# A change to a kernel

A Trainium2 kernel in Tile. Each change is traced through the code before it is run; then its result is given, and at the end why.

## The inputs

From the reference program:

~~~python
D_MODEL = 1024
BATCH = 1
SEQ = 2048
DEPTH = 1
CHUNK = 64
N_LEFT_CHUNKS = 8
HEAD_DIM = 64
D_ATT = 3 * D_MODEL // 8
D_RET = 3 * D_MODEL // 8
D_CONV = D_MODEL - D_ATT - D_RET
D_MIX = D_ATT + D_CONV + D_RET
H_ATT = D_ATT // HEAD_DIM
H_RET = D_RET // HEAD_DIM
CONV_K = 31
REL_CLIP = 128
D_FF = 4 * D_MODEL
D_PLE = 256
ROPE_THETA = 10000.0
EPS = 1e-6
SPLIT_SIZES = [D_ATT, D_ATT, D_ATT, 2 * D_CONV, D_RET, D_RET, D_RET, D_RET]
D_IN = sum(SPLIT_SIZES)
kernel_name = "hymba_style_chunk_causal_hybrid_trunk"
_first_inputs = setup_inputs
_narrow_inputs = setup_inputs
~~~

The reference program's inputs, by name, type and shape:

~~~text
x: float32 [1, 2048, 1024]
p: float32 [1, 1, 2048, 256]
norm_mix_g: float32 [1, 1024]
w_in: float32 [1, 1024, 3200]
qn_g: float32 [1, 64]
kn_g: float32 [1, 64]
rel_bias: float32 [1, 6, 257]
conv_w: float32 [1, 31, 256]
conv_b: float32 [1, 256]
conv_ln_g: float32 [1, 256]
conv_ln_b: float32 [1, 256]
conv_pw_w: float32 [1, 256, 256]
conv_pw_b: float32 [1, 256]
ret_gn_g: float32 [1, 384]
w_o: float32 [1, 1024, 1024]
norm_ffn_g: float32 [1, 1024]
w1: float32 [1, 1024, 4096]
w2: float32 [1, 4096, 1024]
norm_ple_g: float32 [1, 1024]
w_pg: float32 [1, 1024, 1024]
w_ple: float32 [1, 256, 1024]
~~~

## The kernel

This version passes the check below.

~~~python
import math
from contextlib import ExitStack
import numpy as np
import concourse.bass as bass
import concourse.tile as tile
from concourse import mybir
from concourse.masks import make_identity
from concourse._compat import with_exitstack
F32 = mybir.dt.float32
F32R = mybir.dt.float32r
AF = mybir.ActivationFunctionType
ALU = mybir.AluOpType
AX = mybir.AxisListType
P = 128
D = 1024
S = 2048
T = 512
NB = S // T
NT = T // P
KT = D // P
HD = 64
NH = 6
NPAIR = NH // 2
NTAP = 31
DC = 256
DFF = 4096
EPS = 1e-6
UNIT = 1024
HALF = 512
AHEAD = 2500
LATE = -1000
AT, RT = (2, 4, 6), (3, 5, 7)
WOA = [(j, k) for ks in ((0, 1, 2, 3), (4, 5)) for j in range(2) for k in ks] + [(j, k) for j in range(2, KT) for k in range(6)]
@with_exitstack
def trunk(ctx, tc, a, out):
    nc = tc.nc
    V, A, G = nc.vector, nc.scalar, nc.gpsimd
    clk, posn = [0.0], [0.0]
    class PE:
        @staticmethod
        def matmul(o, x, y, start, stop):
            n = y.shape[-1]
            if y.dtype == F32R:
                clk[0] += max(n, 240) / 2200.0 * x.shape[0] / P
            else:
                clk[0] += max(4 * n * x.shape[-1] / P, 240) / 2200.0
            tc.keep_in_program_order(nc.tensor.matmul(o, x, y, start=start, stop=stop))
        @staticmethod
        def transpose(o, x, i):
            clk[0] += 240 / 2200.0
            tc.keep_in_program_order(nc.tensor.transpose(o, x, i))
    cpool = ctx.enter_context(tc.tile_pool(name="const", bufs=1))
    sp = ctx.enter_context(tc.tile_pool(name="sp", bufs=1))
    dram = ctx.enter_context(tc.tile_pool(name="dram", bufs=1, space=bass.MemoryType.DRAM))
    kept, seen = {}, {}
    ps = ctx.enter_context(tc.tile_pool(name="ps", bufs=1, space=bass.MemoryType.PSUM))
    def ctile(name, shape, src=None, dt=F32):
        t = cpool.tile(shape, dt, tag=name, name=name)
        if src is not None:
            nc.sync.dma_start(t, src)
        return t
    def stile(tag, bufs, shape, name=None, dt=F32):
        return sp.tile(list(shape), dt, tag=tag, name=name or tag, bufs=bufs)
    def rawt(name):
        return stile("raw", 2, [P, UNIT], name)
    def big(name, slot):
        return stile(f"big{slot}", 1, [P, 8, T], name, F32R)
    def anat(name):
        return stile("anat", 5, [P, 256], name)
    def rnat(name):
        return stile("rnat", 4, [P, 512], name)
    def etmp(name):
        return stile("et", 4, [P, 256], name)
    def tmp(name, n):
        return stile("t", 4, [P, n], name)
    def kv(name, shape=(P, 512), dt=F32):
        return stile("kv", 17, shape, name, dt)
    def cv(name, dt=F32, n=T):
        return stile("cv", 5, [P, n], name, dt)
    cnt = [0]
    def accb():
        return ps.tile([P, 512], F32, tag="acc", name="acc", bufs=2)
    def sb2(name):
        return ps.tile([P, 1024], F32, tag="s", name=name, bufs=2)
    def wide():
        cnt[0] += 1
        return accb() if cnt[0] % 4 < 2 else sb2("w")[:, :512]
    def rbank(name):
        return ps.tile([P, 512], F32, tag="r", name=name, bufs=1)
    def pob(name):
        return ps.tile([P, T], F32, tag="po", name=name, bufs=1)
    def f(t):
        return t.bitcast(F32)
    def wtile():
        return stile("w", 6, [P, 2, 2, HALF], "w", F32R)
    def wsplit(w, x, n, eng):
        A.activation(w[:, 0, :n], x, AF.Copy)
        eng.tensor_tensor(w[:, 1, :n], x, f(w[:, 0, :n]), ALU.subtract)
    def wstage(key, u, n=HALF):
        d = kept[key] = dram.tile([P, 2, 2, n], F32, tag="k_" + key, name="k_" + key)
        nc.sync.dma_start(d, f(u)[:, :, :, :n])
    def wunit(name, i, n=HALF):
        key = name + "_".join(map(str, i))
        seen[key] = seen.get(key, 0) + 1
        with tc.high_priority(offset=AHEAD):
            u = wtile()
            if key in kept:
                nc.sync.dma_start(f(u)[:, :, :, :n], kept[key])
            else:
                raw = rawt("raw")
                nc.sync.dma_start(raw[:, : 2 * n], a[name][i])
                for c in range(2):
                    wsplit(u[:, c], raw[:, c * n : c * n + n], n, V)
        if key not in kept and seen[key] == (2 if name == "w2" or key in ("wc0", "wc1") else 1):
            wstage(key, u, n)
        return [u[:, 0], u[:, 1]]
    def wnat(name, p, n=HALF):
        ws = [w for i in range(4) for w in wunit(name, (p, i), n)]
        return lambda k: (ws[k][:, 0, :n], ws[k][:, 1, :n])
    def wstat(name, i):
        return blocks(wunit(name, (i,)))
    def blocks(ws):
        return lambda k: tuple(ws[k // 4][:, i, (k % 4) * P : (k % 4) * P + P] for i in range(2))
    def cost(n):
        return 3 * n / 2400.0
    def stream(name, *i):
        got = {}
        def blk(n):
            if n // 8 not in got:
                got.clear()
                got[n // 8] = wunit(name, (*i, n // 8))
            return tuple(got[n // 8][n % 8 // 4][:, s, (n % 4) * P : (n % 4) * P + P] for s in range(2))
        return blk
    def mm3s(o, x, y, start, stop):
        c = cost(o.shape[-1]) / 3
        PE.matmul(o, x[0], y[0], start=start, stop=False)
        yield c
        PE.matmul(o, x[0], y[1], start=False, stop=False)
        yield c
        PE.matmul(o, x[1], y[0], start=False, stop=stop)
    def gemm(items, nk, lag, lhs, rhs, n, evac):
        items = list(items)
        banks = {}
        for step in range((len(items) - 1) * lag + nk):
            for i, it in enumerate(items):
                k = step - i * lag
                if 0 <= k < nk:
                    if k == 0:
                        banks[i] = accb()
                    yield from mm3s(banks[i][:, :n], lhs(it, k), rhs(it, k), k == 0, k == nk - 1)
                    if k == nk - 1:
                        evac(it, banks.pop(i))
                    yield cost(n) / 3
    def tok(xh, xl, k0=0):
        return lambda t, k: (xh[:, k0 + k, t * P : t * P + P], xl[:, k0 + k, t * P : t * P + P])
    def rstd(o, var, n):
        G.tensor_tensor(o, var, nhalf[:, :n], ALU.pow)
    def split_tr(b, hi, lo, scale):
        A.activation(hi, b, AF.Copy, scale=scale)
        V.scalar_tensor_tensor(lo, b, scale, f(hi), ALU.mult, ALU.subtract)
    def stat_steps(w, nk, hi, lo, o, n):
        for k in range(nk):
            yield from mm3s(o, w(k), (hi(k), lo(k)), k == 0, k == nk - 1)
            yield cost(n) / 3
    def low_last(w, nk, hi, lo, o, n):
        c = cost(n) / 3
        for k in range(nk):
            for i in range(2):
                PE.matmul(o, w(k)[i], hi(k), start=(k + i == 0), stop=False)
                yield c
        for k in range(nk):
            PE.matmul(o, w(k)[0], lo(k), start=False, stop=(k == nk - 1))
            yield c
    def sumsq(halves, junk, ss, t):
        for j in range(2):
            A.activation(junk[j], halves[j], AF.Square, scale=1.0 / 32.0, accum_out=ss[:, 2 * t + j : 2 * t + j + 1])
    def meansq(ss, c=0, n=NT):
        v = ss[:, : 2 * NT].rearrange("p (t j) -> p t j", j=2)[:, c : c + n]
        o = ss[:, 2 * NT + c : 2 * NT + c + n]
        V.scalar_tensor_tensor(o, v[:, :, 1], EPS, v[:, :, 0], ALU.add, ALU.add)
        return o
    def rms_split(j, gidx, x, sq):
        h = cur["h"][j]
        g = ng[:, gidx, j : j + 1]
        A.activation(x[0][:, j], h, AF.Copy, scale=g)
        V.scalar_tensor_tensor(x[1][:, j], h, g, f(x[0][:, j]), ALU.mult, ALU.subtract)
        if j == 0:
            A.activation(sq, h, AF.Square)
        else:
            q = tmp("q", T)
            A.activation(q, h, AF.Square)
            V.tensor_tensor(sq, sq, q, ALU.add)
    def rms_rstd(r):
        b = rbank("ms")
        sq = cur["sq"]
        for t in range(NT):
            PE.matmul(b[:, t : t + 1], sq[:, t * P : t * P + P], ones, start=True, stop=True)
        v = stile("rms", 2, [P, 2 * NT])
        V.tensor_scalar(v[:, :NT], b[:, :NT], 1.0 / D, EPS, ALU.mult, ALU.add)
        rstd(v[:, NT:], v[:, :NT], NT)
        yield
        bcast(v[:, NT:], r)
        yield
    def bcast(v, r):
        b = rbank("rb")
        for t in range(NT):
            PE.transpose(b[:, t * P : t * P + P], v[:, t : t + 1].to_broadcast([P, P]), ident)
        A.activation(r, b[:, :T], AF.Copy)
    cur = {}
    W = dict(qk=5.0, st=4.5, ts=2.0, vo=1.6, r0=3.5, r1=2.4, r2=1.8, r3=11, c1=3.5, c2=2.6, c3=0.6)
    def xnorm(blk):
        xh, xl = big("xh", 0), big("xl", 1)
        cur["x"] = xh, xl
        tk = slice(blk * T, blk * T + T)
        ss = stile("xss", 1, [P, 44])
        def stats(t):
            x = [rnat("xs") for _ in range(2)]
            with tc.high_priority(offset=AHEAD):
                for j in range(2):
                    nc.sync.dma_start(x[j], a["x"][blk * T + t * P : blk * T + t * P + P, j * 512 : j * 512 + 512])
            sumsq(x, x, ss, t)
        for k in range(KT):
            raw = rnat("xraw") if blk else kv("xraw")
            with tc.high_priority(offset=AHEAD):
                nc.sync.dma_start(raw, a["xT"][k][:, tk])
            split_tr(raw, xh[:, k], xl[:, k], ng[:, 0, k : k + 1])
            if blk == 0:
                with tc.high_priority(offset=LATE):
                    q = tmp("q", T) if k else kv("sq0")
                    A.activation(q, raw, AF.Square)
                    if k:
                        V.tensor_tensor(sq, sq, q, ALU.add)
                    else:
                        sq = q
            yield
        r = ss[:, 12:16]
        if blk:
            for t in range(NT):
                stats(t)
                yield
            rstd(r, meansq(ss), NT)
        else:
            b = rbank("ms")
            for t in range(NT):
                PE.matmul(b[:, t : t + 1], sq[:, t * P : t * P + P], ones, start=True, stop=True)
            V.tensor_scalar(ss[:, 8:12], b[:, :NT], 1.0 / D, EPS, ALU.mult, ALU.add)
            rstd(r, ss[:, 8:12], NT)
        rk = ss[:, 16:40].rearrange("p (t n) -> p t n", n=NH)
        V.tensor_tensor(rk, kdec.unsqueeze(1).to_broadcast([P, NT, NH]),
                        r.unsqueeze(2).to_broadcast([P, NT, NH]), ALU.mult)
        rh = ss[:, 40:44]
        V.tensor_scalar(rh, r, 0.5, None, ALU.mult)
        cur["r"], cur["rk"], cur["rh"] = r, rk, rh
        yield
    def conv_proj(blk):
        xh, xl = cur["x"]
        hi, lo = (lambda k: xh[:, k]), (lambda k: xl[:, k])
        gls = []
        def sigmoid(b):
            sig = tmp("sig", T)
            V.tensor_tensor(sig, b, cur["R"], ALU.mult)
            A.activation(sig, sig, AF.Tanh, scale=0.5)
            V.scalar_tensor_tensor(sig, sig, 1.0, cur["R"], ALU.add, ALU.mult)
            return sig
        def glu(c, b, sig):
            gl = cv("gl", n=T + NTAP - 1)
            V.tensor_copy(gl[:, : NTAP - 1], hist[:, c])
            V.scalar_tensor_tensor(gl[:, NTAP - 1 :], b, 0.5, sig, ALU.mult, ALU.mult)
            V.tensor_copy(hist[:, c], gl[:, T:])
            gls.append(gl)
        if blk == 0:
            ss = [sb2("cvp") for _ in range(2)]
            bs = [s[:, i * 512 : i * 512 + 512] for s in ss for i in range(2)]
            for i in range(4):
                yield from stat_steps(cur["w"][i], KT, hi, lo, bs[i], T)
        else:
            for c in range(2):
                if c == 0:
                    cur["R"] = cv("R")
                    bcast(cur["r"], cur["R"])
                b = accb()
                yield from stat_steps(wstat("wc", 2 * c), KT, hi, lo, b, T)
                sig = sigmoid(b)
                b = accb()
                yield from stat_steps(wstat("wc", 2 * c + 1), KT, hi, lo, b, T)
                glu(c, b, sig)
        def rest():
            if blk == 0:
                cur["R"] = cv("R")
                bcast(cur["r"], cur["R"])
                yield
                for c in range(2):
                    glu(c, bs[2 * c + 1], sigmoid(bs[2 * c]))
            ys = []
            with tc.high_priority(offset=LATE):
                for c in range(2):
                    gl = gls[c]
                    y = cv("y")
                    V.tensor_scalar(y, gl[:, :T], cw[:, c, 0:1], cvec[:, 0, c : c + 1], ALU.mult, ALU.add)
                    for j in range(1, NTAP):
                        V.scalar_tensor_tensor(y, gl[:, j : j + T], cw[:, c, j : j + 1], y, ALU.mult, ALU.add)
                    ys.append(y)
            cur["ys"] = ys
            yield
        if blk:
            for _ in rest():
                pass
        else:
            cur["rest"] = rest
    def pw_tile():
        pww = stile("rat", 1, [P, 2, 2 * DC], "pww", F32R)
        if "pw" in kept:
            nc.sync.dma_start(f(pww), kept["pw"])
        else:
            raw = tmp("pwraw", 512)
            nc.sync.dma_start(raw, a["pw"])
            A.activation(pww[:, 0], raw, AF.Copy)
            V.tensor_tensor(pww[:, 1], raw, f(pww[:, 0]), ALU.subtract)
            kept["pw"] = dram.tile([P, 2, 2 * DC], F32, tag="k_pw", name="k_pw")
            nc.sync.dma_start(kept["pw"], f(pww))
        return pww
    def consts():
        for t, n in ((gng, "ret_gn_g"), (rmask, "rmask"), (geps, "geps"), (gstate, "gstate")):
            nc.sync.dma_start(t, a[n])
        yield
    def conv_mix():
        ys, pww = cur["ys"], pw_tile()
        mh, ml = mix()
        z = [cv("z") for _ in range(2)]
        for u in range(2):
            b = rbank("cvt")
            b2 = b.rearrange("p (t n) -> p t n", n=DC)
            s6 = stile("s6", 2, [P, 20])
            for i in range(2):
                t = 2 * u + i
                for c in range(2):
                    PE.transpose(b2[:, i, c * P : c * P + P], ys[c][:, t * P : t * P + P], ident)
            for i in range(2):
                V.bn_stats(s6[:, 6 * i : 6 * i + 6], b2[:, i])
                V.bn_aggr(s6[:, 12 + 2 * i : 14 + 2 * i], s6[:, 6 * i : 6 * i + 6])
            mv = s6[:, 12:16].rearrange("p (t c) -> p t c", c=2)
            V.tensor_scalar(s6[:, 16:18], mv[:, :, 1], EPS, None, ALU.add)
            rstd(s6[:, 18:20], s6[:, 16:18], 2)
            for i in range(2):
                V.tensor_scalar(z[u][:, i * DC : i * DC + DC], b2[:, i], s6[:, 12 + 2 * i : 13 + 2 * i],
                                s6[:, 18 + i : 19 + i], ALU.subtract, ALU.mult)
            yield W["c1"]
        hl = []
        for c in range(2):
            b = rbank("cvb")
            for t in range(NT):
                PE.transpose(b[:, t * P : t * P + P], z[t // 2][:, (t % 2) * DC + c * P : (t % 2) * DC + c * P + P], ident)
            u = tmp("u", T)
            A.activation(ys[c], b, AF.Tanh, bias=cvh[:, 1, c : c + 1], scale=cvh[:, 0, c : c + 1])
            A.activation(u, b, AF.Identity, bias=cvh[:, 1, c : c + 1], scale=cvh[:, 0, c : c + 1])
            V.scalar_tensor_tensor(ys[c], ys[c], 1.0, u, ALU.add, ALU.mult)
            yh, yl = cv("yh", F32R), cv("yl", F32R)
            A.activation(yh, ys[c], AF.Copy)
            V.tensor_tensor(yl, ys[c], f(yh), ALU.subtract)
            hl.append((yh, yl))
            yield W["c2"]
        yield W["c3"]
        for c in range(2):
            b = rbank("cpw")
            w = lambda k: tuple(pww[:, i, k * DC + c * P : k * DC + c * P + P] for i in range(2))
            for k in range(2):
                for _ in mm3s(b, w(k), hl[k], k == 0, k == 1):
                    yield 0
                yield 0
            bias = cvec[:, 3, c : c + 1]
            A.activation(mh[:, c], b, AF.Identity, bias=bias)
            V.scalar_tensor_tensor(ml[:, c], b, bias, f(mh[:, c]), ALU.add, ALU.subtract)
            yield W["c2"]
    def att_proj(p):
        xh, xl = cur["x"]
        r = cur["r"]
        nats = [None] * NT
        v = kv("v", (P, NT, P))
        cur["an", p], cur["v", p] = nats, v
        def evac(t, b):
            n = anat("an")
            raw, sq = etmp("qk"), etmp("sq")
            rt = r[:, t : t + 1]
            A.activation(raw, b[:, :256], AF.Copy, scale=rt)
            A.activation(v[:, t], b[:, 256:384], AF.Copy, scale=rt)
            A.activation(sq, raw, AF.Square)
            ss = stile("ass", 4, [P, 12])
            V.tensor_reduce(ss[:, 0:4], sq.rearrange("p (g d) -> p g d", d=HD), AX.X, ALU.add)
            V.tensor_scalar(ss[:, 4:8], ss[:, 0:4], 1.0 / HD, EPS, ALU.mult, ALU.add)
            rstd(ss[:, 8:12], ss[:, 4:8], 4)
            V.tensor_tensor(n.rearrange("p (g d) -> p g d", d=HD), raw.rearrange("p (g d) -> p g d", d=HD),
                            ss[:, 8:12].unsqueeze(2).to_broadcast([P, 4, HD]), ALU.mult)
            nats[t] = n
        rhs = wnat("wa", p, 384)
        yield from gemm(range(NT), KT, 5, tok(xh, xl), lambda t, k: rhs(k), 384, evac)
    def mix():
        if "m" not in cur:
            cur["m"] = big("mh", 2), big("ml", 3)
        return cur["m"]
    def att_mix(p):
        nats, v = cur["an", p], cur["v", p]
        kprev, vprev = kvc[p]
        hs = slice(0, HD), slice(HD, P)
        q = [kv("q", dt=F32R) for _ in range(2)]
        k = [kv("k", dt=F32R) for _ in range(2)]
        b = sb2("qkT")
        for j in range(2):
            for t in range(NT):
                PE.transpose(b[:, j * T + t * P : j * T + t * P + P], nats[t][:, j * P : j * P + P], ident)
        for j, (x, gain) in enumerate(((q, qg), (k, kg))):
            split_tr(b[:, j * T : j * T + T], x[0], x[1], gain[:, 0:1])
        yield W["qk"]
        rs = stile("rs", 2, [P, 16])
        bias = []
        for h in range(2):
            bt = stile("bias", 2, [P, 640])
            with tc.high_priority(offset=200):
                nc.sync.dma_start(bt, a["bias"][2 * p + h])
            bias.append(bt)
        po = pob("po")
        def scores(t):
            x = slice(t * P, t * P + P)
            ss = [sb2("sc") for _ in range(2)]
            c0 = t * P if kprev is not None else 512
            c1 = 512 + (t + 1) * P
            segs = [(k, 0, 512, c1 - 512)]
            if kprev is not None:
                segs.append((kprev, c0, c0, 512 - c0))
            for kk, ko, so, n in segs:
                for i, (a_, b_) in enumerate(((0, 0), (0, 1), (1, 0))):
                    for h in range(2):
                        PE.matmul(ss[h][:, so : so + n], q[a_][hs[h], x], kk[b_][hs[h], ko : ko + n],
                                  start=(i == 0), stop=(i == 2))
            n = c1 - c0
            out = []
            for h, s in enumerate(ss):
                pt = tmp("pt", 640)
                nm = stile("nm", 3, [P, 1])
                V.tensor_tensor_reduce(pt[:, :n], s[:, c0:c1], bias[h][:, 640 - n :], -1.0, 3e38,
                                       ALU.add, ALU.min, nm[:, 0:1])
                A.activation(pt[:, :n], pt[:, :n], AF.Exp, bias=nm[:, 0:1], scale=-1.0,
                             accum_out=rs[:, 2 * t + h : 2 * t + h + 1])
                out.append((s, pt, c0 // P, n // P))
            return out
        def trans(t, h, s, pt, g0, nch):
            n = nch * P
            for c in range(nch):
                PE.transpose(s[:, c * P : c * P + P], pt[:, c * P : c * P + P], ident)
            pT = tmp("pT", 640)
            if h == 0:
                A.activation(pT[:, :n], s[:, :n], AF.Copy)
            else:
                V.tensor_copy(pT[:, :n], s[:, :n])
            return pT
        def values(t, pT, g0, nch):
            for c in range(nch):
                g = g0 + c
                vv = vprev[:, g] if g < 4 else v[:, g - 4]
                for h in range(2):
                    hr = slice(h * HD, h * HD + HD)
                    PE.matmul(po[hr, t * P : t * P + P], vv[:, hr], pT[h][:, c * P : c * P + P],
                              start=(c == 0), stop=(c == nch - 1))
        sc = []
        def both(t):
            sc[:] = scores(t)
            return clk[0] + W["st"]
        rdy = both(0)
        pT = span = None
        for t in range(NT):
            yield rdy - clk[0]
            if t:
                values(t - 1, pT, *span)
            pT = [trans(t, h, *sc[h]) for h in range(2)]
            span = sc[0][2:]
            yield W["ts"]
            if t < NT - 1:
                rdy = both(t + 1)
        V.reciprocal(rs[:, 8:16], rs[:, 0:8])
        rb = tmp("rb", T).rearrange("p (t n) -> p t n", n=P)
        V.tensor_copy(rb.rearrange("p t (h d) -> p (t h) d", d=HD),
                      rs[:, 8:16].unsqueeze(2).to_broadcast([P, 8, HD]))
        yield W["vo"]
        b = sb2("rT")
        for i in range(NT):
            PE.transpose(b[:, i * P : i * P + P], rb[:, i], ident)
        rT = tmp("rT", T)
        A.activation(rT, b[:, :T], AF.Copy)
        values(NT - 1, pT, *span)
        yield 0
        kvc[p] = k, v
        mh, ml = mix()
        V.tensor_tensor(rT, po, rT, ALU.mult)
        A.activation(mh[:, AT[p]], rT, AF.Copy)
        V.tensor_tensor(ml[:, AT[p]], rT, f(mh[:, AT[p]]), ALU.subtract)
        yield 0
    def ret_proj(blk, p):
        xh, xl = cur["x"]
        r, rk = cur["r"], cur["rk"]
        if p == 0:
            cs = cur["cs"] = stile("cs", 1, [P, NT, 96])
            with tc.high_priority(offset=200):
                nc.sync.dma_start(cs, a["rope"][blk])
        cs = cur["cs"]
        nats = [None] * NT
        cur["rn", p] = nats
        def evac(t, b):
            n = rnat("rn")
            raw, rb = etmp("rqk"), etmp("rb")
            rt = r[:, t : t + 1]
            A.activation(raw, b[:, :256], AF.Copy, scale=rt)
            for h in range(2):
                x = slice(256 + h * HD, 256 + h * HD + HD)
                A.activation(n[:, x], b[:, x], AF.Copy, scale=rk[:, t, 2 * p + h : 2 * p + h + 1])
            A.activation(n[:, 384:], b[:, 384:], AF.Copy, scale=cur["rh"][:, t : t + 1])
            bc = lambda x, m: x.unsqueeze(1).to_broadcast([P, m, 32])
            r4 = raw.rearrange("p (g s d) -> p g s d", s=2, d=32)
            b4 = rb.rearrange("p (g s d) -> p g s d", s=2, d=32)
            V.tensor_tensor(b4[:, :, 0], r4[:, :, 1], bc(cs[:, t, 32:64], 4), ALU.mult)
            V.tensor_tensor(b4[:, :, 1], r4[:, :, 0], bc(cs[:, t, 64:], 4), ALU.mult)
            V.tensor_tensor(n[:, :256].rearrange("p (g d) -> p g d", d=32), raw.rearrange("p (g d) -> p g d", d=32),
                            bc(cs[:, t, :32], 8), ALU.mult)
            V.tensor_tensor(n[:, :256], n[:, :256], rb, ALU.add)
            e = etmp("e")[:, :P]
            A.activation(e, n[:, 384:], AF.Tanh)
            V.scalar_tensor_tensor(n[:, 384:], e, 1.0, n[:, 384:], ALU.add, ALU.mult)
            nats[t] = n
        rhs = wnat("wr", p)
        yield from gemm(range(NT), KT, 5, tok(xh, xl), lambda t, k: rhs(k), 512, evac)
    def ret_mix(p):
        ns = cur["rn", p]
        hrs = slice(0, HD), slice(HD, P)
        now, nxt = st[p]
        st[p].reverse()
        b = rbank("rkv")
        for t in range(NT):
            PE.matmul(b[:, t * P : t * P + P], ns[t][:, P : 2 * P], ns[t][:, 256:384], start=True, stop=True)
        states = [now] + stm + [nxt]
        for t in range(NT):
            for hr in hrs:
                V.scalar_tensor_tensor(states[t + 1][hr, hr], states[t][hr, hr], gstate[hr, p : p + 1],
                                       b[hr, t * P + hr.start : t * P + hr.stop], ALU.mult, ALU.add)
        yield W["r0"]
        b = rbank("rqT")
        for t in range(NT):
            PE.transpose(b[:, t * P : t * P + P], ns[t][:, :P], ident)
        qT = stile("rq", 1, [P, T])
        for h, hr in enumerate(hrs):
            V.tensor_copy(qz[hr, :, h], b[hr].rearrange("p (t n) -> p t n", n=P))
        A.activation(qT, b, AF.Copy)
        yield W["r1"]
        b = rbank("rkT")
        for t in range(NT):
            PE.transpose(b[:, t * P : t * P + P], ns[t][:, P : 2 * P], ident)
        kT = stile("rk", 1, [P, T])
        A.activation(kT, b, AF.Copy)
        yield W["r1"]
        at = stile("rat", 1, [P, NT, 2 * P])
        mask = rmask[:, 2 * p : 2 * p + 2].rearrange("p h n -> p (h n)").unsqueeze(1).to_broadcast([P, 2, 2 * P])
        for u in range(2):
            b = rbank("rsc")
            for i in range(2):
                t = 2 * u + i
                PE.matmul(b[:, i * 256 : i * 256 + 256], kT[:, t * P : t * P + P],
                          qz[:, t].rearrange("p h n -> p (h n)"), start=True, stop=True)
            V.tensor_tensor(at[:, 2 * u : 2 * u + 2], b.rearrange("p (t n) -> p t n", n=256), mask, ALU.mult)
            yield W["r2"]
        b = rbank("rout")
        for t in range(NT):
            PE.matmul(b[:, t * P : t * P + P], qT[:, t * P : t * P + P], states[t], start=True, stop=False)
            for h in range(2):
                PE.matmul(b[:, t * P + h * HD : t * P + h * HD + HD], at[:, t, h * P : h * P + P],
                          ns[t][:, 256 + h * HD : 256 + h * HD + HD], start=False, stop=(h == 1))
        o = stile("ro", 1, [P, T])
        A.activation(o, b, AF.Copy)
        g6 = stile("g6", 1, [P, 80])
        mv = g6[:, 48:64].rearrange("p (g c) -> p g c", c=2)
        for g in range(8):
            V.bn_stats(g6[:, 6 * g : 6 * g + 6], o[:, g * HD : g * HD + HD])
            V.bn_aggr(g6[:, 48 + 2 * g : 50 + 2 * g], g6[:, 6 * g : 6 * g + 6])
        V.tensor_tensor(g6[:, 64:72].rearrange("p (t h) -> p t h", h=2), mv[:, :, 1].rearrange("p (t h) -> p t h", h=2),
                        geps[:, 2 * p : 2 * p + 2].unsqueeze(1).to_broadcast([P, NT, 2]), ALU.add)
        rstd(g6[:, 72:80], g6[:, 64:72], 8)
        o3 = o.rearrange("p (g d) -> p g d", d=HD)
        V.tensor_tensor(o3, o3, mv[:, :, 0].unsqueeze(2).to_broadcast([P, 8, HD]), ALU.subtract)
        V.tensor_tensor(o3, o3, g6[:, 72:80].unsqueeze(2).to_broadcast([P, 8, HD]), ALU.mult)
        for t in range(NT):
            x = slice(t * P, t * P + P)
            V.tensor_tensor(o[:, x], o[:, x], ns[t][:, 384:], ALU.mult)
        yield W["r3"]
        mh, ml = mix()
        b = rbank("roT")
        for t in range(NT):
            PE.transpose(b[:, t * P : t * P + P], o[:, t * P : t * P + P], ident)
        split_tr(b, mh[:, RT[p]], ml[:, RT[p]], gng[:, p : p + 1])
        yield 0
    def wo_a(blk):
        mh, ml = mix()
        tk = slice(blk * T, blk * T + T)
        h = cur["h"] = [kv("h") for _ in range(KT)]
        with tc.high_priority(offset=AHEAD):
            for j in range(KT):
                nc.sync.dma_start(h[j], a["xT"][j][:, tk])
        w = stream("w_oa")
        banks = {}
        for i, (j, k) in enumerate(WOA):
            if k == 0:
                banks[j] = accb()
            yield from mm3s(banks[j], w(i), (mh[:, k], ml[:, k]), k == 0, k == 5)
            if k == 5:
                with tc.high_priority(offset=60):
                    V.tensor_tensor(h[j], h[j], banks.pop(j), ALU.add)
            yield cost(T) / 3
    def wo_b():
        mh, ml = mix()
        h = cur["h"]
        x = cur["x2"] = big("xh", 0), big("xl", 1)
        sq = cur["sq"] = rnat("sq")
        cur["r2"] = None
        w = stream("w_ob")
        for j in range(KT):
            b = wide()
            for k in range(2):
                yield from mm3s(b, w(2 * j + k), (mh[:, 6 + k], ml[:, 6 + k]), k == 0, k == 1)
                if k == 1:
                    with tc.high_priority(offset=60):
                        V.tensor_tensor(h[j], h[j], b, ALU.add)
                    rms_split(j, 1, x, sq)
                yield cost(T) / 3
        del cur["m"]
    def norm2():
        r = cv("r2")
        for _ in rms_rstd(r):
            yield
        cur["r2"] = r
    def ffn1(g):
        hid = cur["hid", g] = big("hid", 2 + g % 2)
        xh, xl = cur["x2"]
        held = []
        def evac(j, b):
            r = tmp("r", T)
            s = tmp("s", T)
            V.scalar_tensor_tensor(r, b, 0.0, cur["r2"], ALU.max, ALU.mult)
            A.activation(hid[:, j], r, AF.Square)
            A.activation(s, r, AF.Square)
            V.tensor_tensor(hid[:, 4 + j], s, f(hid[:, j]), ALU.subtract)
        for j in range(4):
            b = wide()
            steps = (low_last if g == j == 0 else stat_steps)(wstat("w1", 4 * g + j), KT, lambda k: xh[:, k], lambda k: xl[:, k], b, T)
            for c in steps:
                while held and cur["r2"] is not None:
                    evac(*held.pop(0))
                yield c
            held.append((j, b))
        while held:
            evac(*held.pop(0))
    def ffn2(g, last):
        h, hid = cur["h"], cur["hid", g]
        if last:
            x = cur["x3"] = big("xh", 0), big("xl", 1)
            sq = cur["sq"] = cv("sq")
        w = stream("w2", g)
        for j in range(KT):
            b = wide()
            for k in range(4):
                yield from mm3s(b, w(4 * j + k), (hid[:, k], hid[:, 4 + k]), k == 0, k == 3)
                if k == 3:
                    V.tensor_tensor(h[j], h[j], b, ALU.add)
                    if last:
                        rms_split(j, 2, x, sq)
                yield cost(T) / 3
    def late():
        x = cur["x3"] = big("xh", 2), big("xl", 3)
        sq = cur["sq"] = rnat("sq")
        for j in range(KT):
            rms_split(j, 2, x, sq)
            yield
    def late_rstd():
        cur["r3"] = stile("ro", 1, [P, T], "r3")
        yield from rms_rstd(cur["r3"])
    def ple_load(blk):
        pt = cur["pt"] = []
        with tc.high_priority(offset=AHEAD):
            for k in range(2):
                raw = tmp("praw", T)
                nc.sync.dma_start(raw, a["pT"][k][:, blk * T : blk * T + T])
                ph, pl = f(rnat("ph")).bitcast(F32R), f(rnat("pl")).bitcast(F32R)
                A.activation(ph, raw, AF.Copy)
                V.tensor_tensor(pl, raw, f(ph), ALU.subtract)
                pt.append((ph, pl))
        yield
    def gate(blk, half):
        xh, xl = cur["x3"]
        h = cur["h"]
        tk = slice(blk * T, blk * T + T)
        pt = cur["pt"]
        w = stream("w_g", half)
        held = []
        for i in range(4):
            j = 4 * half + i
            end = blk == NB - 1 and j == KT - 1
            ws = [w(10 * i + k) for k in range(10)]
            for x in (slice(0, T // 2), slice(T // 2, T)) if end else (slice(0, T),):
                n = x.stop - x.start
                gt = tmp("gate", T)[:, :n]
                o = None
                for k in (*range(2), *range(2, 10)) if j == 0 else (*range(2, 10), *range(2)):
                    if k == 0:
                        o = e = sb2("ple")[:, :n]
                    elif k == 2:
                        o = b = accb()[:, :n]
                    y = pt[k] if k < 2 else (xh[:, k - 2], xl[:, k - 2])
                    yield from mm3s(o, ws[k], (y[0][:, x], y[1][:, x]), k in (0, 2), k in (1, 9))
                    if k == 9:
                        V.tensor_tensor(gt, b, cur["r3"][:, x], ALU.mult)
                        A.activation(gt, gt, AF.Tanh, scale=0.5)
                    if k == (9 if j == 0 else 1):
                        V.scalar_tensor_tensor(gt, gt, 1.0, e, ALU.add, ALU.mult)
                        V.scalar_tensor_tensor(h[j][:, x], gt, 0.5, h[j][:, x], ALU.mult, ALU.add)
                        held.append((out[j * P : j * P + P, blk * T + x.start : blk * T + x.stop], h[j][:, x]))
                    if held and (end or k == 6):
                        nc.sync.dma_start(*held.pop())
                    yield cost(n) / 3
        while held:
            nc.sync.dma_start(*held.pop())
    kvc = [(None, None)] * NPAIR
    ng_ = DFF // 512
    segs, start = [], {}
    total = [0.0]
    def seg(name, gen, c):
        start[name] = (total[0], c)
        segs.append(gen)
        total[0] += c
    cP, cA = 32 * cost(512), 32 * cost(384)
    for b in range(NB):
        seg(("conv", b), lambda b=b: conv_proj(b), cP)
        if b:
            for half in range(2):
                seg(("gate", b - 1, half), lambda b=b, half=half: gate(b - 1, half), cP + 8 * cost(512))
        for p in range(NPAIR):
            seg(("ap", b, p), lambda p=p: att_proj(p), cA)
            seg(("rp", b, p), lambda b=b, p=p: ret_proj(b, p), cP)
        seg(("woa", b), lambda b=b: wo_a(b), 48 * cost(512))
        seg(("wob", b), wo_b, 16 * cost(512))
        seg(("g1", b, 0), lambda: ffn1(0), cP)
        for g in range(ng_):
            if g + 1 < ng_:
                seg(("g1", b, g + 1), lambda g=g: ffn1(g + 1), cP)
            seg(("g2", b, g), lambda b=b, g=g: ffn2(g, g == ng_ - 1 and b == NB - 1), cP)
    for half in range(2):
        seg(("gate", NB - 1, half), lambda half=half: gate(NB - 1, half), cP + 8 * cost(512))
    tasks = []
    AS, RS, RT0, CS, CE, RE, LE, LF, NE, NF, GE, GF, AS0, CS0, CE0 = 0.4, 0.35, 0.09, 0.4, 0.5, 0.95, 0.4, 0.7, 0.4, 0.55, 0.16, 0.22, 0.4, 0.5, 0.5
    def at(name, frac):
        s, c = start[name]
        return s + frac * c
    def spread(n, t0, t1):
        return [t0 + (t1 - t0) * i / (n - 1) for i in range(n)]
    def place(gen, ts):
        tasks.append([ts, gen, None])
    chains = [[], []]
    def chain(i, gen, start, end):
        chains[i].append([start, end, gen, None, 0.0])
    L = NB - 1
    place(lambda: first, [at(("conv", 0), 0.9)])
    place(lambda: cur["rest"](), [at(("ap", 0, 0), 0.03), at(("ap", 0, 0), 0.07)])
    place(consts, [at(("rp", 0, 0), 0.3)])
    for b in range(NB):
        if b:
            place(lambda b=b: xnorm(b), spread(13, at(("g2", b - 1, 6), 0.05), at(("g2", b - 1, 7), 0.95)))
            place(late, spread(8, at(("conv", b), 0.01), at(("conv", b), LE)))
            place(lambda b=b: ple_load(b - 1), [at(("conv", b), 0.3)])
            place(late_rstd, [at(("conv", b), LF), at(("conv", b), LF + 0.28)])
        for p in range(NPAIR):
            nxt = ("rp", b, p + 1) if p < 2 else ("wob", b)
            chain(0, lambda p=p: att_mix(p), at(("rp", b, p), AS if b or p else AS0), at(nxt, AS if p < 2 else 0.0))
            chain(1, lambda p=p: ret_mix(p), at(("ap", b, p + 1), RS) if p < 2 else at(("woa", b), RT0),
                  at(nxt, RE if p < 2 else 0.0))
            if p == 0:
                chain(1, conv_mix, at(("ap", b, 1), CS0), at(("rp", b, 2), CE0))
        place(norm2, [at(("g1", b, 0), NE), at(("g1", b, 0), NF)])
    place(lambda: ple_load(L), [at(("g2", L, 7), 0.0)])
    place(late_rstd, [at(("gate", L, 0), GE), at(("gate", L, 0), GF)])
    def advance(pos):
        posn[0] = pos
        for t in list(tasks):
            while t[0] and t[0][0] <= pos:
                t[0].pop(0)
                if t[2] is None:
                    t[2] = t[1]()
                next(t[2], None)
            if not t[0]:
                for _ in t[2]:
                    pass
                tasks.remove(t)
        for c in chains:
            while c and c[0][0] <= pos:
                t = c[0]
                if t[1] > pos and clk[0] < t[4]:
                    break
                if t[3] is None:
                    t[3] = t[2]()
                try:
                    d = next(t[3])
                    t[4] = clk[0] + d + 0.01
                except StopIteration:
                    c.pop(0)
    with tc.high_priority(offset=AHEAD):
        nhalf = ctile("nhalf", [P, 8])
        G.memset(nhalf, -0.5)
        ng = ctile("ng", [P, 3, KT])
        ident = ctile("ident", [P, P])
        make_identity(nc, ident)
        ones = ctile("ones", [P, 1])
        A.activation(ones, nhalf[:, 0:1], AF.Copy, scale=-2.0)
        kdec = ctile("kdec", [P, NH], a["kdec"])
    first = xnorm(0)
    raw = rawt("raw")
    u = wtile()
    with tc.high_priority(offset=3 * AHEAD):
        nc.sync.dma_start(ng, a["norm_g"])
    for c in range(2):
        with tc.high_priority(offset=AHEAD):
            next(first)
        x = slice(c * HALF, c * HALF + HALF)
        with tc.high_priority(offset=2 * AHEAD):
            nc.sync.dma_start(raw[:, x], a["wc"][0][:, x])
        with tc.high_priority(offset=AHEAD):
            wsplit(u[:, c], raw[:, x], HALF, V)
    seen["wc0"] = 1
    cur["w"] = [blocks([u[:, 0], u[:, 1]])]
    for k in range(2, KT):
        next(first)
        if k == 3:
            cur["w"].append(wstat("wc", 1))
    cur["w"] += [wstat("wc", i) for i in (2, 3)]
    qg = ctile("qg", [P, 1], a["qn_g"])
    V.tensor_scalar(qg, qg, HD ** -0.5, None, ALU.mult)
    kg = ctile("kg", [P, 1], a["kn_g"])
    cw = ctile("cw", [P, 2, NTAP], a["conv_w"])
    cvec = ctile("cvec", [P, 4, 2], a["cvec"])
    cvh = ctile("cvh", [P, 2, 2])
    V.tensor_scalar(cvh, cvec[:, 1:3], 0.5, None, ALU.mult)
    gng = ctile("gng", [P, NPAIR])
    rmask = ctile("rmask", [P, NH, P])
    geps = ctile("geps", [P, NH])
    gstate = ctile("gstate", [P, NPAIR])
    hist = ctile("hist", [P, 2, NTAP - 1])
    G.memset(hist, 0.0)
    qz = ctile("qz", [P, NT, 2, P])
    G.memset(qz, 0.0)
    st = []
    for p in range(NPAIR):
        st.append([ctile(f"st{p}{i}", [P, P]) for i in range(2)])
        for x in st[p]:
            G.memset(x, 0.0)
    stm = [ctile(f"stm{i}", [P, P]) for i in range(NT - 1)]
    for x in stm:
        G.memset(x, 0.0)
    pos = 0.0
    for gen in segs:
        for c in gen():
            pos += c
            advance(pos)
    advance(1e9)
def _consts():
    pos = np.arange(S, dtype=np.float32)
    inv = np.float32(10000.0) ** (-np.arange(0, HD, 2, dtype=np.float32) / np.float32(HD))
    ang = pos[:, None] * inv[None, :]
    cs = np.concatenate([np.cos(ang), -np.sin(ang), np.sin(ang)], axis=1).astype(np.float32)
    rope = cs.reshape(NB, NT, P, 96).transpose(0, 2, 1, 3)
    g = 1.0 - 2.0 ** (-5.0 - np.arange(NH, dtype=np.float64))
    lg = np.log(g)
    n = np.arange(P)
    k_, q_ = n[:, None], n[None, :]
    same = (k_ // 64) == (q_ // 64)
    dist = np.where(same, np.abs(q_ - k_), q_ - k_)
    keep = same | (q_ > k_)
    ex = dist - (q_ + 1) - (127 - k_)
    mask = np.where(keep[:, None, :], np.exp(lg[None, :, None] * ex[:, None, :]), 0.0)
    qd = np.exp(lg[None, :] * (n[:, None] + 1)) / 8.0
    kd = np.exp(lg[None, :] * (127 - n[:, None]))
    gst = np.repeat(np.exp(lg * P).reshape(NPAIR, 2).T, HD, axis=0)
    c = lambda x: np.ascontiguousarray(x, dtype=np.float32)
    return dict(rope=c(rope), rmask=c(mask), kdec=c(kd), geps=c(EPS / (qd * qd)), gstate=c(gst))
def _layout(i):
    c = np.ascontiguousarray
    o = {}
    o["x"] = i["x"][0]
    o["pT"] = c(i["p"][0, 0].T).reshape(2, P, S)
    o["xT"] = c(i["x"][0].T).reshape(KT, P, S)
    o["norm_g"] = c(np.stack([i["norm_mix_g"][0], i["norm_ffn_g"][0], i["norm_ple_g"][0]]).reshape(3, KT, P).transpose(2, 0, 1))
    win = i["w_in"][0]
    def units(cols, nu):
        n = cols.shape[1]
        nk = cols.shape[0] // (nu * P)
        return cols.reshape(nu, nk, P, n).transpose(0, 2, 1, 3).reshape(nu, P, nk * n)
    def pair(offs, p):
        return np.concatenate([win[:, f + p * P : f + p * P + P] for f in offs], axis=1)
    o["wa"] = c(np.stack([units(pair((0, 384, 768), p), 4) for p in range(NPAIR)]))
    o["wr"] = c(np.stack([units(pair((1664, 2048, 2432, 2816), p), 4) for p in range(NPAIR)]))
    o["wc"] = c(np.concatenate([units(win[:, f : f + P], 1) for f in (1408, 1152, 1536, 1280)]))
    o["pw"] = c(units(i["conv_pw_w"][0], 1)[0])
    wo = i["w_o"][0].reshape(8, P, D)[[3, 4, 0, 5, 1, 6, 2, 7]].reshape(D, D)
    def blocks(w, order):
        b = [w[k * P : k * P + P, j * P : j * P + P] for j, k in order]
        return np.concatenate(b, axis=1).reshape(P, -1, 8 * P).transpose(1, 0, 2)
    o["w_oa"] = c(blocks(wo, WOA))
    o["w_ob"] = c(blocks(wo, [(j, k) for j in range(KT) for k in (6, 7)]))
    w1 = i["w1"][0]
    o["w1"] = c(np.concatenate([units(w1[:, f : f + P], 1) for f in range(0, DFF, P)]))
    w2 = i["w2"][0]
    o["w2"] = c(np.stack([blocks(w2, [(j, 4 * g + k) for j in range(KT) for k in range(4)]) for g in range(8)]))
    wg = np.concatenate([i["w_ple"][0], i["w_pg"][0]], axis=0)
    o["w_g"] = c(np.stack([blocks(wg, [(4 * f + j, k) for j in range(4) for k in range(10)]) for f in range(2)]))
    q = np.arange(P)[:, None]
    j = np.arange(640)[None, :]
    rel = np.clip(512 + q - j, -128, 128) + 128
    dead = ((q < 64) & (j >= 576)) | ((q >= 64) & (j < 64))
    o["bias"] = c(np.where(dead[None], np.float32(-1e30), i["rel_bias"][0][:, rel]))
    o["qn_g"] = c(np.tile(i["qn_g"][0], 2)[:, None])
    o["kn_g"] = c(np.tile(i["kn_g"][0], 2)[:, None])
    o["conv_w"] = c(i["conv_w"][0].T.reshape(2, P, NTAP).transpose(1, 0, 2))
    o["cvec"] = c(np.stack([i[k][0].reshape(2, P) for k in ("conv_b", "conv_ln_g", "conv_ln_b", "conv_pw_b")]).transpose(2, 0, 1))
    o["ret_gn_g"] = c(i["ret_gn_g"][0].reshape(NPAIR, P).T)
    o.update(_consts())
    return o
def kernel(**inputs):
    import concourse.bacc as _bacc
    from concourse.bass_utils import run_bass_kernel_spmd as _run
    nc = _bacc.Bacc("TRN2", target_bir_lowering=False, num_devices=1, dynamic_dma_scratch_size=1024)
    arrays, aps = {}, {}
    for name, arr in _layout({k: np.asarray(v) for k, v in inputs.items()}).items():
        arr = np.ascontiguousarray(arr)
        arrays[f"in_{name}_dram"] = arr
        aps[name] = nc.dram_tensor(f"in_{name}_dram", arr.shape, mybir.dt.from_np(arr.dtype), kind="ExternalInput").ap()
    o = nc.dram_tensor("out_0_dram", (D, S), F32, kind="ExternalOutput").ap()
    with tile.TileContext(nc) as tc:
        trunk(tc, aps, o)
    r = _run(nc, [arrays], core_ids=[0])
    return np.ascontiguousarray(r.results[0]["out_0_dram"].T).reshape(1, S, D)
~~~

## The check

Each version is built for the chip and then run in the instruction-level simulator with its race detector on. The run must end, and the outputs must be finite and agree with the reference within bounds. A version can fail by a data race, a semaphore race, a deadlock, NaN or inf, wrong values, a read of memory that it has not written, or a refusal by the build. The simulator fills memory that was never written with NaN and refuses most reads of bytes that still belong to an earlier tile. Tile gives a tile its slot at its first write; tiles of one tag take their slots in the order in which the code first writes them, while other ready work may be reordered; a deadlock over slots is found when the kernel is built.

## Change 1, to the kernel above

~~~diff
--- before.py
+++ after.py
@@ -207,7 +207,7 @@
             PE.transpose(b[:, t * P : t * P + P], v[:, t : t + 1].to_broadcast([P, P]), ident)
         A.activation(r, b[:, :T], AF.Copy)
     cur = {}
-    W = dict(qk=5.0, st=4.5, ts=2.0, vo=1.6, r0=3.5, r1=2.4, r2=1.8, r3=11, c1=3.5, c2=2.6, c3=0.6)
+    W = dict(qk=5.0, st=4.5, ts=2.0, vo=1.6, r0=3.5, r1=2.4, r2=1.8, r3=11, c1=5.0, c2=4.0, c3=0.6)
     def xnorm(blk):
         xh, xl = big("xh", 0), big("xl", 1)
         cur["x"] = xh, xl
@@ -308,23 +308,27 @@
         else:
             cur["rest"] = rest
     def pw_tile():
-        pww = stile("rat", 1, [P, 2, 2 * DC], "pww", F32R)
+        hl = [kv("pww", (P, 2 * DC), F32R) for _ in range(2)]
         if "pw" in kept:
-            nc.sync.dma_start(f(pww), kept["pw"])
+            for i in range(2):
+                nc.sync.dma_start(f(hl[i]), kept["pw"][i])
         else:
             raw = tmp("pwraw", 512)
             nc.sync.dma_start(raw, a["pw"])
-            A.activation(pww[:, 0], raw, AF.Copy)
-            V.tensor_tensor(pww[:, 1], raw, f(pww[:, 0]), ALU.subtract)
-            kept["pw"] = dram.tile([P, 2, 2 * DC], F32, tag="k_pw", name="k_pw")
-            nc.sync.dma_start(kept["pw"], f(pww))
-        return pww
+            A.activation(hl[0], raw, AF.Copy)
+            V.tensor_tensor(hl[1], raw, f(hl[0]), ALU.subtract)
+            kept["pw"] = [dram.tile([P, 2 * DC], F32, tag=f"k_pw{i}", name=f"k_pw{i}") for i in range(2)]
+            for i in range(2):
+                nc.sync.dma_start(kept["pw"][i], f(hl[i]))
+        return hl
     def consts():
         for t, n in ((gng, "ret_gn_g"), (rmask, "rmask"), (geps, "geps"), (gstate, "gstate")):
             nc.sync.dma_start(t, a[n])
         yield
     def conv_mix():
-        ys, pww = cur["ys"], pw_tile()
+        pww = pw_tile()
+        yield 0
+        ys = cur["ys"]
         mh, ml = mix()
         z = [cv("z") for _ in range(2)]
         for u in range(2):
@@ -362,7 +366,7 @@
         yield W["c3"]
         for c in range(2):
             b = rbank("cpw")
-            w = lambda k: tuple(pww[:, i, k * DC + c * P : k * DC + c * P + P] for i in range(2))
+            w = lambda k: tuple(pww[i][:, k * DC + c * P : k * DC + c * P + P] for i in range(2))
             for k in range(2):
                 for _ in mm3s(b, w(k), hl[k], k == 0, k == 1):
                     yield 0
@@ -757,7 +761,8 @@
         return [t0 + (t1 - t0) * i / (n - 1) for i in range(n)]
     def place(gen, ts):
         tasks.append([ts, gen, None])
-    chains = [[], []]
+    chains = [[], [], []]
+    rfree = [0.0]
     def chain(i, gen, start, end):
         chains[i].append([start, end, gen, None, 0.0])
     L = NB - 1
@@ -770,13 +775,15 @@
             place(late, spread(8, at(("conv", b), 0.01), at(("conv", b), LE)))
             place(lambda b=b: ple_load(b - 1), [at(("conv", b), 0.3)])
             place(late_rstd, [at(("conv", b), LF), at(("conv", b), LF + 0.28)])
+        if b:
+            chain(2, conv_mix, at(("ap", b, 1), 0.6), at(("rp", b, 2), 0.9))
+        else:
+            chain(2, conv_mix, at(("ap", b, 2), 0.9 - 0.9), at(("rp", b, 2), 0.9))
         for p in range(NPAIR):
             nxt = ("rp", b, p + 1) if p < 2 else ("wob", b)
             chain(0, lambda p=p: att_mix(p), at(("rp", b, p), AS if b or p else AS0), at(nxt, AS if p < 2 else 0.0))
             chain(1, lambda p=p: ret_mix(p), at(("ap", b, p + 1), RS) if p < 2 else at(("woa", b), RT0),
                   at(nxt, RE if p < 2 else 0.0))
-            if p == 0:
-                chain(1, conv_mix, at(("ap", b, 1), CS0), at(("rp", b, 2), CE0))
         place(norm2, [at(("g1", b, 0), NE), at(("g1", b, 0), NF)])
     place(lambda: ple_load(L), [at(("g2", L, 7), 0.0)])
     place(late_rstd, [at(("gate", L, 0), GE), at(("gate", L, 0), GF)])
@@ -795,13 +802,15 @@
         for c in chains:
             while c and c[0][0] <= pos:
                 t = c[0]
-                if t[1] > pos and clk[0] < t[4]:
+                if t[1] > pos and clk[0] < (t[4] if c is chains[0] else max(t[4], rfree[0])):
                     break
                 if t[3] is None:
                     t[3] = t[2]()
                 try:
                     d = next(t[3])
                     t[4] = clk[0] + d + 0.01
+                    if c is not chains[0]:
+                        rfree[0] = clk[0] + 2.0
                 except StopIteration:
                     c.pop(0)
     with tc.high_priority(offset=AHEAD):
~~~

### Trace

1. The diff, hunk by hunk.
 - `W`: `c1` 3.5→5.0, `c2` 2.6→4.0; these are pacing values only.
 - `pw_tile`: one `rat` tile becomes two `kv` tiles [128, 512] F32R (tag of 17 slots). `kept["pw"]` becomes two DRAM tiles, `k_pw0` and `k_pw1`.
 - `conv_mix`: `pw_tile()` moves first, with a `yield 0` before `cur["ys"]` is read.
 - `w` lambda: indexes `pww[i][:, ...]`.
 - `chains`: three lists, plus `rfree`.
 - Placement: `conv_mix` leaves chain 1 for chain 2, with new starts and deadlines.
 - `advance`: chains 1 and 2 share the gate `rfree`, set to `clk + 2.0` after each step. PSUM tag `r` (`bufs=1`) is used by both.

2. Do the new `pww` operands keep shape and contents? Block 0 writes `hl[0]` with `A.activation` and `hl[1]` with the subtraction, both [128, 512], from `raw`. Both go to DRAM tiles of [128, 512] and come back by DMA into tiles of the same shape. The largest column is `k*DC + c*P + P` = 256+128+128 = 512. The `hl` in `pw_tile` is a local of its own, while `conv_mix` builds another for `(yh, yl)`. The matmul receives F32R tiles as before. Closed.

3. Is `ys` there when read? `rest` runs at `ap(0,0)` fractions 0.03 and 0.07, and chain 2 starts block 0 at `ap(0,2)` fraction 0. Later blocks set `cur["ys"]` inside `conv_proj`, before `ap`. Closed.

4. Do 17 `kv` slots suffice? In a later block the history holds 3×3 = 9. From `ap(b,1)` 0.6: 9 + v0 + four q/k + v1 + two `pww` = 17. During `att_mix(1)`: 9 + v1 + 4 + v2 + 2 = 17. During `att_mix(2)`: 9 + v2 + 4 + 2 = 16. The eight `h` tiles begin in `wo_a`, after the conv deadline `rp(b,2)` 0.9 has forced `conv_mix` to its end. The previous block's `h` ends with `gate(b-1,1)`, before `ap(b,0)`. The count is exactly full but closes.

5. Does releasing tag `rat` from `pww` cost anything? `at` is now its only user, a smaller set of lifetimes. Closed.

6. Can two users of the single `r` slot be open together? In `ret_mix`, each `rbank` is filled and evacuated before the next `yield`. The transposing parts of `conv_mix` do likewise. The last part does not:
 `b = rbank("cpw")`
 `for _ in mm3s(b, w(k), hl[k], k == 0, k == 1): yield 0`
 `yield 0`
 That gives six yields between the first matmul into `cpw` and the evacuation `A.activation(mh[:, c], b, ...)`. Before the change both generators were in chain 1, where `c.pop(0)` had to come before the next generator started. Now only `rfree` separates them.

7. Does `rfree` protect the open bank? It expires 2.0 µs after any step and gates chain 2 itself too: `clk[0] < (... max(t[4], rfree[0]))`. So each of the six resumptions costs at least 2.0 µs before the deadline, and one `cpw` bank stays open about 12 µs. When the gate expires, `for c in chains` visits chain 1 before chain 2. A due `ret_mix` step therefore runs inside the open interval.

8. Is one due there? Block 0 by hand, with clk counted from the start of `ap(0,2)`. A main-stream matmul advances clk by 0.17 or 0.23 for 0.16 or 0.21 of position, a ratio of about 1.09.
 - Conv: weight load at 0, first `cvt` at about 2, ready again at about 7.5.
 - `ret_mix(1)` starts at position 0.35×15.36 = 5.4, clk about 6.5 to 8. `rkv` costs 4×0.233 = 0.93.
 - Conv `cvt` second at about 9.4; `rqT` at 12; `rkT` at 15; conv `cvb` c=0 at 17.
 - `rsc` at about 20. After it `rfree` and the `r2` wait expire almost together and chain 1 is first, so the second `rsc` comes at 23 and `rout` at 26, ending near 27.7. `W["r3"]` = 11 makes `roT` due at about 38.7.
 - Conv `cvb` c=1 at about 30, wait 4.0; the `c3` yield consumes a step near 34.3 and `rfree` holds to 36.3. The first `cpw` matmul is at about 36.4, and the bank is open until about 48.4.
 The `roT` step at 38.7 falls inside.

9. Are the deadlines a way out? The conv deadline is position 15.36 + 0.9×20.48 = 33.8, and that of `ret_mix(1)` is 15.36 + 0.95×20.48 = 34.8. At clk 38.8 the inserted chain work is roughly 13 µs (retention 5.6, conv about 2, attention the rest), leaving about 26 of main stream, position near 24. Neither is forced yet. Margin of the estimate: relative to the end of `rout`, the open bank spans about +9 to +20 and `roT` is due at +11. An attention step before the end of `rout` that shifts clk by 1 or 2 moves both together. Even if conv takes its second `cpw` matmul first, `ret_mix` is next at the following expiry, still with matmuls of `cpw` left.

10. What does that trace produce? The PE order is `cpw` matmul 1 (perhaps 2), then the transposes into `roT`, then the remaining `cpw` matmuls. Tag `r` has one slot, so `roT` can have its first write only when `cpw` is released, after all its accessors, including the later matmuls and the ScalarE and VectorE evacuation. Could the scheduler move those matmuls ahead? Both PE wrappers apply `tc.keep_in_program_order`, so the remaining `cpw` matmuls must follow the `roT` transposes. That is a cycle: transposes wait for the slot, the slot waits for the matmuls, and the matmuls wait for the transposes. No write lands in a live bank, so this is not a data race.

11. Do later blocks escape? `conv_mix` starts at `ap(b,1)` 0.6, and its `cpw` phase comes about 25 to 30 µs later and lasts about 28. `ret_mix(1)` starts 6.1 + 20.5 + 5.4 = 32 positions after conv, about 35 µs of main stream plus the inserted chain work, perhaps inside or near an open `cpw`; its steps are 2 to 4 µs apart, except for the `W["r3"]` = 11 before `roT`. A second opportunity for the same cycle recurs in blocks 1 to 3.

12. Weighing. Shapes, `ys` and the `kv` count close. The one fault is the single `r` slot held across yields while another chain may allocate from it. The hand timing puts the overlap in block 0, with further chances in each later block, and the fixed PE order leaves no rescheduling. The forecast is a slot deadlock found when the kernel is built. The remaining doubt is the approximate clock arithmetic.

Verdict before the run: it deadlocks (chance of passing: 5 in 100).

### Result

The version deadlocked.

~~~text
DeadlockException: Deadlock detected!
Tile cs_5998 (needed by I-5999, InstDMACopy from kernel.py::506) is waiting for a slot of tag 'cs' (without tag= or offset=, a tile's tag is its name) of pool 'sp' (bufs=1); all of that tag's slots are held by cs_582.
Tile bias_6118 (needed by I-6119, InstDMACopy from kernel.py::422) is waiting for a slot of tag 'bias' (without tag= or offset=, a tile's tag is its name) of pool 'sp' (bufs=2); all of that tag's slots are held by bias_2030, bias_2032.
Tile w_2354 (needed by I-2357, InstActivation from kernel.py::97) is waiting for a slot of tag 'w' (without tag= or offset=, a tile's tag is its name) of pool 'sp' (bufs=6); all of that tag's slots are held by w_1864, w_1873, w_1882, w_1891, w_2172, w_2245.
Tile raw_2488 (needed by I-2489, InstDMACopy from kernel.py::111) is waiting for a slot of tag 'raw' (without tag= or offset=, a tile's tag is its name) of pool 'sp' (bufs=2); all of that tag's slots are held by raw_2355, raw_2453.
Tile roT_1988 (needed by I-1989, InstMatmult from kernel.py::51) is waiting for a slot of tag 'r' of pool 'ps' (bufs=1); all of that tag's slots are held by cpw_1964.
Tile h_2159 (needed by I-2167, InstDMACopy from kernel.py::606) is waiting for a slot of tag 'kv' of pool 'sp' (bufs=17); all of that tag's slots are held by h_2155, h_2156, h_2157, h_2158, k_1290, k_1291, k_1972, k_1973, k_681, k_682, pww_1496, pww_1497, q_1970, q_1971, v_1457, v_314, v_841.
If the tiles on a line above must be live at the same time, raise bufs= for their tag or give some of them another tag.
  line 946, in kernel: with tile.TileContext(nc) as tc:
~~~

## Trying a fix

Steps 6 and 10 found it: roT_1988 waits for the one slot of tag r, held by cpw_1964, whose remaining matmuls follow in TensorE's fixed order. The w, raw, cs, bias and h lines are likely the queue behind. The yields inside cpw must go.

~~~diff
--- before.py
+++ after.py
@@ -370,6 +370,5 @@
             for k in range(2):
                 for _ in mm3s(b, w(k), hl[k], k == 0, k == 1):
-                    yield 0
-                yield 0
+                    pass
             bias = cvec[:, 3, c : c + 1]
             A.activation(mh[:, c], b, AF.Identity, bias=bias)
~~~

All six matmuls and both evacuations of cpw now come before the next yield, so no r bank stays open across a switch between chains 1 and 2. The kv count stays at 17, exactly full, with pww done before h. The shared rfree delays rout, whose rn tiles the next ret_proj needs before its third acc bank; by hand it still comes several microseconds early. That clock estimate is the main risk. Chance of passing: 87 in 100.

The patched version passed the check.

The run confirms that the patch cures the fault; it was not run on a chip. It gives up the pauses between the six `cpw` matmuls, where other chains and the main stream could step in; the separate chain and its pacing stay. "The yields inside cpw must go" is too strong: barring chain 1 while `cpw` is open would also do.

## Why change 1 failed

A tag with one slot allows no second tile until every access to the first has finished, and instructions kept in program order cannot be moved ahead to free it. The single slot and the fixed order both come from the code: `bufs=1` in `rbank` and `tc.keep_in_program_order` in the PE wrappers. Before the change the same yields were safe, because `c.pop(0)` came before chain 1's next generator started.

On a chip. The build stops while the instructions are being ordered, so no program exists and nothing reaches a chip.

The trace in hindsight. The forecast was right, with the real cause. Steps 6, 7 and 10 decided it and hold. The message settles the doubt of steps 8 and 9: `roT` does fall inside the open `cpw`. It also fits block 0, since the kv holders are three pairs of `k`, three `v`, two `q`, two `pww` and four `h`, 17 in all. Step 4's count is incomplete: `att_mix(2)` has its deadline only at the start of `wo_b`, so its `q` and `k` can be live when `wo_a` asks for eight `h`. In block 0 that makes 19 even without `pww`, so some `h` loads must wait for slots. The hand clock values themselves are confirmed by no run. The recurrence in later blocks (step 11) was never seen, because the build stopped first, and the patched version removes its possibility by the same edit.

To carry over. When a generator moves to another chain, check every yield made while it holds a tile whose tag may have no slot left for the other chain, as with the one slot of `r`; a delay between steps does not ensure that the last use of the tile comes before the other chain's allocation, and in-order PE instructions can turn the overlap into a slot cycle.
